# A change to a kernel

A Trainium2 kernel in Tile. Each change is traced through the code before it is run; then its result is given, and at the end why.

## The inputs

From the reference program:

~~~python
D_MODEL = 1024
BATCH = 1
SEQ = 2048
DEPTH = 2
MEM_LEN = 256
MIX_W = D_MODEL
GROUP_W = MIX_W // 4
N_FOX_HEADS = 4
N_SB_HEADS = 4
N_MLA_HEADS = 4
N_MEM_HEADS = 4
HEAD_DIM = GROUP_W // 4
MLA_Q_RANK = 256
MLA_KV_RANK = 128
MLA_NOPE = HEAD_DIM
MLA_ROPE = 32
MLA_V = GROUP_W // N_MLA_HEADS
ROPE_THETA = 10000.0
BLOCK_Q = 128
LN_EPS = 1e-5
RMS_EPS = 1e-6
FOX_FORGET_BIAS_INIT = 3.0
DEEPNORM_ALPHA = (2 * DEPTH) ** 0.25
DEEPNORM_BETA = (8 * DEPTH) ** -0.25
SPLIT_SIZES = (GROUP_W, GROUP_W, GROUP_W, N_FOX_HEADS,
               GROUP_W, GROUP_W, GROUP_W,
               MLA_Q_RANK, MLA_KV_RANK, MLA_ROPE,
               GROUP_W,
               MIX_W)
IN_COLS = sum(SPLIT_SIZES)
kernel_name = 'hybrid_fox_stickbreak_mla_memory_deepnorm'
_drawn_inputs = setup_inputs
def setup_inputs(seed: int = 0) -> dict:
    key = jax.random.key(seed)
    ks = jax.random.split(key, 18)
    f32 = jnp.float32
    nrm = lambda k, shape: jax.random.normal(k, shape, f32)
    return {
        'x': nrm(ks[0], (BATCH, SEQ, D_MODEL)),
        'mem': nrm(ks[1], (BATCH, MEM_LEN, D_MODEL)),
        'ln_in_g': 1.0 + 0.02 * nrm(ks[2], (D_MODEL,)),
        'ln_in_b': 0.02 * nrm(ks[3], (D_MODEL,)),
        'mem_ln_g': 1.0 + 0.02 * nrm(ks[4], (D_MODEL,)),
        'mem_ln_b': 0.02 * nrm(ks[5], (D_MODEL,)),
        'w_in': nrm(ks[6], (DEPTH, D_MODEL, IN_COLS)) * D_MODEL ** -0.5,
        'b_forget': FOX_FORGET_BIAS_INIT + 0.1 * nrm(ks[7], (DEPTH, N_FOX_HEADS)),
        'mla_q_norm_g': 1.0 + 0.02 * nrm(ks[8], (DEPTH, MLA_Q_RANK)),
        'w_mla_q_up': nrm(ks[9], (DEPTH, MLA_Q_RANK, N_MLA_HEADS * (MLA_NOPE + MLA_ROPE))) * MLA_Q_RANK ** -0.5,
        'mla_kv_norm_g': 1.0 + 0.02 * nrm(ks[10], (DEPTH, MLA_KV_RANK)),
        'w_mla_kv_up': nrm(ks[11], (DEPTH, MLA_KV_RANK, N_MLA_HEADS * (MLA_NOPE + MLA_V))) * MLA_KV_RANK ** -0.5,
        'w_mem_kv': nrm(ks[12], (DEPTH, D_MODEL, 2 * GROUP_W)) * D_MODEL ** -0.5,
        'w_out': nrm(ks[13], (DEPTH, MIX_W, D_MODEL)) * (MIX_W ** -0.5 * DEEPNORM_BETA),
        'ln_g': 1.0 + 0.02 * nrm(ks[14], (DEPTH, D_MODEL)),
        'ln_b': 0.02 * nrm(ks[15], (DEPTH, D_MODEL)),
    }
def setup_inputs(seed=0):
    import zlib
    import numpy as np
    out = dict(_drawn_inputs(seed))
    spreads = {}
    factors = {'mem': 3.798,
     'ln_in_g': 2.77,
     'ln_in_b': 2.906,
     'mem_ln_g': 8.0,
     'mem_ln_b': 8.0,
     'b_forget': 64.0,
     'mla_q_norm_g': 8.0,
     'w_mla_q_up': 3.846,
     'mla_kv_norm_g': 8.0,
     'w_mla_kv_up': 3.198,
     'w_mem_kv': 3.494}
    for name, (base, spread) in spreads.items():
        noise = np.random.default_rng([zlib.crc32(name.encode()), seed]).standard_normal(out[name].shape)
        drawn = base * np.exp(spread * noise) if base else spread * noise
        out[name] = __import__('jax').numpy.asarray(drawn.astype(out[name].dtype))
    for name, factor in factors.items():
        out[name] = (out[name] * factor).astype(out[name].dtype)
    return out
~~~

## The kernel

This version passes the check below. Parts that the changes do not touch are left out, as marked.

~~~python
import math
from contextlib import ExitStack
import concourse.bass as bass
import concourse.tile as tile
from concourse import bass_isa, mybir
from concourse.masks import make_identity
from concourse._compat import with_exitstack
F16 = mybir.dt.float16
BF16 = mybir.dt.bfloat16
F32 = mybir.dt.float32
I32 = mybir.dt.int32
AF = mybir.ActivationFunctionType
ALU = mybir.AluOpType
AX = mybir.AxisListType
D = 1024
S = 2048
DEPTH = 2
MEM = 256
P = 128
KC = D // P
NT = S // P
NCH = S // 512
LN_EPS = 1e-5
RMS_EPS = 1e-6
ALPHA = (2 * DEPTH) ** 0.25
HEAD_SCALE = 0.125
MLA_SCALE = 96.0 ** -0.5
EXPM = 0x7F800000
NEG = -1.0e38
C_Q = {"fox": 0, "sb": 772, "mem": 1956}
C_K = {"fox": 256, "sb": 1028}
C_V = {"fox": 512, "sb": 1284}
C_F, C_CQ, C_KR, C_G = 768, 1540, 1924, 2212
E20 = 2.0 ** -20
PAIRS = [("sb", 0), ("sb", 1), ("fox", 0), ("fox", 1), ("mla", 0), ("mla", 1), ("mem", 0), ("mem", 1)]
KCOF = {"fox": 0, "sb": 2, "mla": 4, "mem": 6}
@with_exitstack
def hybrid_kernel(ctx: ExitStack, tc: tile.TileContext, x, mem, ln_in_g, ln_in_b, mem_ln_g, mem_ln_b,
# ... lines 39 to 44 left out
    def pool(name, bufs, space=None):
        if space is None:
            return ctx.enter_context(tc.tile_pool(name=name, bufs=bufs))
        return ctx.enter_context(tc.tile_pool(name=name, bufs=bufs, space=space))
    cp = pool("cp", 1)
    hp = pool("hp", NCH)
    kp = pool("kp", 5)
    vp = pool("vp", 5)
    qp = pool("qp", 2)
    qrp = pool("qrp", 1)
    stp = pool("stp", 2)
    rawp = pool("rawp", 2)
    wp = pool("wp", 4)
    ptp = pool("ptp", 8)
    sbp = pool("sbp", 2)
    phl = pool("phl", 2)
    gp = pool("gp", 1)
    op = pool("op", 1)
    bigp = pool("bigp", 2)
    smp = pool("smp", 6)
    scp = pool("scp", 1)
    ps_s = pool("ps_s", 2, bass.MemoryType.PSUM)
    ps_o = pool("ps_o", 2, bass.MemoryType.PSUM)
    ps_p = pool("ps_p", 2, bass.MemoryType.PSUM)
    dr = pool("dr", 1, bass.MemoryType.DRAM)
    V, A, G, T = nc.vector, nc.scalar, nc.gpsimd, nc.tensor
    dma = nc.sync.dma_start
    dmaT = nc.sync.dma_start_transpose
    uid = [0]
    def nm(s):
        uid[0] += 1
        return f"{s}_{uid[0]}"
    id_bf = cp.tile([P, P], BF16, name="id_bf")
    make_identity(nc, id_bf)
    id_f = cp.tile([P, P], F32, name="id_f")
    make_identity(nc, id_f)
    masks = {}
    for kind, base in (("c", 0), ("s", -1)):
        m = cp.tile([P, P], BF16, name="mask_" + kind)
        G.memset(m, 0.0)
        G.affine_select(m, m, pattern=[[-1, P]], compare_op=ALU.is_ge, fill=NEG, base=base, channel_multiplier=1)
        masks[kind] = m
    one = cp.tile([P, 1], F32, name="one")
    V.memset(one, 1.0)
    sc_all = scp.tile([P, 400], F32, name="sc_all")
    sc_at = [0]
    def sc_tile(n=1):
        sc_at[0] += n
        assert sc_at[0] <= 400
        return sc_all[:, sc_at[0] - n:sc_at[0]]
    def pow2(bound, n=1):
        s, u = sc_tile(n), sc_tile(n)
        V.tensor_scalar(bound, bound, 2.0 ** -90, None, op0=ALU.max)
        V.tensor_scalar(s.bitcast(I32), bound.bitcast(I32), EXPM, EXPM, op0=ALU.bitwise_and, op1=ALU.bitwise_xor)
        V.tensor_scalar(u.bitcast(I32), bound.bitcast(I32), EXPM, None, op0=ALU.bitwise_and)
        V.tensor_scalar(s, s, 2.0 ** 13, None, op0=ALU.mult)
        V.tensor_scalar(u, u, 2.0 ** -14, None, op0=ALU.mult)
        return s, u
    def absmax(dst, src):
        V.tensor_reduce(dst, src, axis=AX.X, op=ALU.max, apply_absolute_value=True)
    def allmax(m, n):
        r = smp.tile([P, 8], F32, name=nm("am"), tag="sm")
        G.partition_all_reduce(r[:, :n], m[:, :n], P, bass_isa.ReduceOp.max)
        return r
    def split(hi, lo, src, s, eng=0):
        A.activation(hi, src, AF.Copy, scale=s)
        V.scalar_tensor_tensor(lo, src, s, hi, op0=ALU.mult, op1=ALU.subtract)
    def wprep(srcs, n=P):
        raws, res = [], []
        m = smp.tile([P, 8], F32, name=nm("wm"), tag="sm")
        for j, src in enumerate(srcs):
            r = rawp.tile([P, KC, n], F32, name=nm("raw"), tag="raw")
            dma(r, src.rearrange("(k p) n -> p k n", p=P))
            absmax(m[:, j:j + 1], r.rearrange("p k n -> p (k n)"))
            raws.append(r)
        if len(srcs) > 1:
            V.tensor_reduce(m[:, 7:8], m[:, :len(srcs)], axis=AX.X, op=ALU.max)
            b = allmax(m[:, 7:8], 1)
        else:
            b = allmax(m, 1)
        s, u = pow2(b[:, 0:1])
        for r in raws:
            w = wp.tile([P, 2, KC, n], F16, name=nm("w"), tag="w")
            split(w[:, 0], w[:, 1], r, s)
            res.append(w)
        return res, s, u
    def bound_gb(g, b, f):
        m = smp.tile([P, 8], F32, name=nm("gb"), tag="sm")
        absmax(m[:, 0:1], g)
        if b is None:
            V.tensor_scalar(m[:, 2:3], m[:, 0:1], f, None, op0=ALU.mult)
        else:
            absmax(m[:, 1:2], b)
            V.tensor_scalar(m[:, 2:3], m[:, 0:1], m[:, 1:2], f, op0=ALU.add, op1=ALU.mult)
        return pow2(m[:, 2:3])
    def rsqrt(v, n):
        y = smp.tile([P, 8], F32, name=nm("ry"), tag="sm")[:, :n]
        t = smp.tile([P, 8], F32, name=nm("rt"), tag="sm")[:, :n]
        V.tensor_scalar(y.bitcast(I32), v.bitcast(I32), 1, None, op0=ALU.logical_shift_right)
        V.tensor_scalar(y.bitcast(I32), y.bitcast(I32), -1.0, float(0x5F3759DF), op0=ALU.mult, op1=ALU.add)
        for _ in range(4):
            V.scalar_tensor_tensor(t, y, 0.5, y, op0=ALU.mult, op1=ALU.mult)
            V.tensor_tensor(t, t, v, op=ALU.mult)
            V.scalar_tensor_tensor(y, t, 1.5, y, op0=ALU.subtract, op1=ALU.mult)
        V.tensor_copy(v, y)
    def load_gb(g, b):
        t = bigp.tile([P, 2, D], F32, name=nm("gb"), tag="big")
        dma(t[:, 0], g.partition_broadcast(P))
        dma(t[:, 1], b.partition_broadcast(P))
        return t
    def layer_norm(xt, gb):
        st = smp.tile([P, 2, 6], F32, name=nm("bst"), tag="bst")
        xv = xt.rearrange("p (a f) -> p a f", a=2)
        for a in range(2):
            V.bn_stats(st[:, a], xv[:, a])
        mv = smp.tile([P, 8], F32, name=nm("mv"), tag="sm")
        V.bn_aggr(mv[:, 0:2], st)
        V.tensor_scalar(mv[:, 2:3], mv[:, 1:2], LN_EPS, None, op0=ALU.add)
        rsqrt(mv[:, 2:3], 1)
        V.tensor_scalar(xt, xt, mv[:, 0:1], mv[:, 2:3], op0=ALU.subtract, op1=ALU.mult)
        G.tensor_tensor(xt, xt, gb[:, 0], op=ALU.mult)
        V.tensor_tensor(xt, xt, gb[:, 1], op=ALU.add)
    def to_T(xt, s, dst_hi, dst_lo):
        h = phl.tile([P, 2, D], F16, name=nm("hl"), tag="phl")
        split(h[:, 0], h[:, 1], xt, s)
        dmaT(dst_hi, h[:, 0])
        dmaT(dst_lo, h[:, 1])
    def mm3(ps, lw, rw, first=True, last=True):
        n = len(lw)
        for k in range(n):
            (lh, ll), (rh, rl) = lw[k], rw[k]
            T.matmul(ps, lh, rh, start=(first and k == 0), stop=False)
            T.matmul(ps, lh, rl, start=False, stop=False)
            T.matmul(ps, ll, rh, start=False, stop=(last and k == n - 1))
    def hilo(ps, s, rows=P, n=512):
        t = stp.tile([P, 2, 512], F16, name=nm("hilo"), tag="hilo")
        A.activation(t[:rows, 0, :n], ps, AF.Copy, scale=s)
        V.scalar_tensor_tensor(t[:rows, 1, :n], ps, s, t[:rows, 0, :n], op0=ALU.mult, op1=ALU.subtract)
        return t
    def k_stack(t, dst, n):
        for h in range(2):
            for a in range(2):
                dma(dst[a * 64:(a + 1) * 64, h, :n], t[h * 64:(h + 1) * 64, a, :n])
    def q_stack(t, dst):
        for h in range(2):
            dma(dst[0:64, h], t[h * 64:(h + 1) * 64])
            dma(dst[64:128, h, 0], t[h * 64:(h + 1) * 64, 1])
            dma(dst[64:128, h, 1], t[h * 64:(h + 1) * 64, 0])
    memTd = dr.tile([P, 2, KC, MEM], F16, name="memTd")
    def mem_prologue():
        gb = load_gb(mem_ln_g, mem_ln_b)
        s, u = bound_gb(gb[:, 0], gb[:, 1], 32.0)
        mt = [ptp.tile([P, KC, MEM], F16, name=nm("memT"), tag="pt") for _ in range(2)]
        for t in range(2):
            xt = rawp.tile([P, D], F32, name=nm("mx"), tag="raw")
            dma(xt, mem[t * P:(t + 1) * P])
            layer_norm(xt, gb)
            to_T(xt, s, mt[0][:, :, t * P:(t + 1) * P], mt[1][:, :, t * P:(t + 1) * P])
        for a in range(2):
            dma(memTd[:, a], mt[a])
        return s, u
    def scores(kind, h, i, b, qs, ks, qr, kr):
        n = min(1024, (i + 1) * P - 1024 * b)
        ps = ps_s.tile([P, 1024], F32, name=nm("s"), tag="s")
# ... lines 209 to 224 left out
        return ps, n
    def emit_T(hl, n, pt, j):
        for a in range(2):
            dmaT(pt[a][:, 0:n // P, j, :], hl[:, a, :n])
    def softmax_tile(kind, h, i, j, qs, ks, qr, kr, fb, sc, nsc, pts):
        sm = smp.tile([P, 8], F32, name=nm("sm"), tag="sm")
        sbt = sbp.tile([P, S], F32, name=nm("sb"), tag="sb")
# ... lines 232 to 248 left out
        for b in range(nb):
            n = min(1024, n_all - 1024 * b)
            src = sbt[:, b * 1024:b * 1024 + n]
            hl = phl.tile([P, 2, 1024], F16, name=nm("hl"), tag="phl")
# ... lines 253 to 255 left out
    def stick_tile(h, i, j, qs, ks, sc, nsc, pts):
        nb = i // 8 + 1
        carry = None
        for b in range(nb - 1, -1, -1):
            ps, n = scores("sb", h, i, b, qs, ks, None, None)
            at = sbp.tile([P, 2, 1024], F32, name=nm("sg"), tag="sb")
            A.activation(at[:, 1, :n], ps[:, :n], AF.Sigmoid, scale=nsc)
            A.activation(at[:, 0, :n], ps[:, :n], AF.Sigmoid, scale=sc)
            keep, w = at[:, 1, :n], at[:, 0, :n]
            V.tensor_tensor_scan(keep[:, ::-1], keep[:, ::-1], keep[:, ::-1],
                                 1.0 if carry is None else carry, op0=ALU.mult, op1=ALU.bypass)
            if carry is None:
                V.tensor_scalar(w[:, n - 1:n], w[:, n - 1:n], 2.0 ** 15, None, op0=ALU.mult)
            else:
                V.tensor_scalar(w[:, n - 1:n], w[:, n - 1:n], carry, 2.0 ** 15, op0=ALU.mult, op1=ALU.mult)
            V.scalar_tensor_tensor(w[:, :n - 1], w[:, :n - 1], 2.0 ** 15, keep[:, 1:n], op0=ALU.mult, op1=ALU.mult)
            if b:
                ct = smp.tile([P, 8], F32, name=nm("cy"), tag="sm")
                V.tensor_copy(ct[:, 0:1], keep[:, 0:1])
                carry = ct[:, 0:1]
            hl = phl.tile([P, 2, 1024], F16, name=nm("hl"), tag="phl")
            G.tensor_scalar(hl[:, 0, :n], w, 1.0, 1.0, op0=ALU.mult, op1=ALU.mult)
            V.tensor_tensor(hl[:, 1, :n], w, hl[:, 0, :n], op=ALU.subtract)
            emit_T(hl, n, pts[b], j)
    def gate_out(o_ps, ncol, og, h):
        tmp = op.tile([64, 512], F32, name=nm("ot"), tag="ot")
        A.copy(tmp[:, :ncol], o_ps[64:128, :ncol])
        V.tensor_tensor(og[h * 64:(h + 1) * 64, :ncol], o_ps[0:64, :ncol], tmp[:, :ncol], op=ALU.add)
    def emit_g(og, sg, ncol, dst):
        V.scalar_tensor_tensor(og[:, :ncol], og[:, :ncol], 2.0 ** -30, sg, op0=ALU.mult, op1=ALU.mult)
        gh = op.tile([P, 2, 512], F16, name=nm("gh"), tag="gh")
        A.copy(gh[:, 0, :ncol], og[:, :ncol])
        V.tensor_tensor(gh[:, 1, :ncol], og[:, :ncol], gh[:, 0, :ncol], op=ALU.subtract)
        dma(dst, gh[:, :, :ncol])
    def layer(l, hT, s_h, u_h, s_m, u_m, ah):
        gd = dr.tile([KC, P, 2, S], F16, name=f"gd{l}")
        qd = dr.tile([2, P, 2, S], F16, name=f"qd{l}")
        kd = dr.tile([2, P, 2, S], F16, name=f"kd{l}")
        rd = dr.tile([2, 64, 2, S], F16, name=f"rd{l}")
        vd = dr.tile([2, NCH, P, 4, 2, P], F16, name=f"vd{l}")
        krd = dr.tile([P, NT, P], F16, name=f"krd{l}")
        fd = dr.tile([4, S], F32, name=f"fd{l}")
        U_G = sc_tile(8)
        W = w_in[l]
        info = {}
        def hops(c, kcs=range(KC)):
            return [(hT[c][:, 0, k, :], hT[c][:, 1, k, :]) for k in kcs]
        def htile(c, t):
            return [(hT[c][:, 0, k, t * P:(t + 1) * P], hT[c][:, 1, k, t * P:(t + 1) * P]) for k in range(KC)]
        def wops(w):
            return [(w[:, 0, k], w[:, 1, k]) for k in range(KC)]
        def S_of(s, u, s_x, u_x):
            S_, U_ = sc_tile(), sc_tile()
            V.tensor_scalar(S_, s, s_x, E20, op0=ALU.mult, op1=ALU.mult)
            V.tensor_scalar(U_, u, u_x, 2.0 ** 20, op0=ALU.mult, op1=ALU.mult)
            return S_, U_
        def latent():
            gqk = bigp.tile([P, 3, P], F32, name=nm("gqk"), tag="big")
            dma(gqk[:, 0:2].rearrange("p a b -> p (a b)"), mla_q_norm_g[l].partition_broadcast(P))
            dma(gqk[:, 2], mla_kv_norm_g[l].partition_broadcast(P))
            s_cq, u_cq = bound_gb(gqk[:, 0:2].rearrange("p a b -> p (a b)"), None, 16.0)
            s_ck, u_ck = bound_gb(gqk[:, 2], None, 16.0)
            V.tensor_scalar(gqk[:, 0:2], gqk[:, 0:2], s_cq, None, op0=ALU.mult)
            V.tensor_scalar(gqk[:, 2], gqk[:, 2], s_ck, None, op0=ALU.mult)
            (w1, w2), s1, u1 = wprep([W[:, C_CQ:C_CQ + P], W[:, C_CQ + P:C_CQ + 2 * P]])
            (w3,), s3, u3 = wprep([W[:, C_CQ + 2 * P:C_CQ + 3 * P]])
            rawt = rawp.tile([P, KC, 36], F32, name=nm("raw"), tag="raw")
            dma(rawt[:, :, 0:32], W[:, C_KR:C_KR + 32].rearrange("(k p) n -> p k n", p=P))
            dma(rawt[:, :, 32:36], W[:, C_F:C_F + 4].rearrange("(k p) n -> p k n", p=P))
            m = smp.tile([P, 8], F32, name=nm("wm"), tag="sm")
# ... lines 326 to 328 left out
            wsm = qrp.tile([P, 2, 800], F16, name=nm("wsm"), tag="qr")
# ... lines 330 to 335 left out
            u_f = sc_tile()
            V.tensor_scalar(u_f, u4, u_h, None, op0=ALU.mult)
            rq = rawp.tile([P, 2, 4, 96], F32, name=nm("raw"), tag="raw")
            dma(rq, w_mla_q_up[l].rearrange("(k p) (h d) -> p k h d", p=P, d=96))
            m = smp.tile([P, 8], F32, name=nm("wm"), tag="sm")
            absmax(m[:, 0:1], rq.rearrange("p k h d -> p (k h d)"))
            b = allmax(m, 1)
            s5, u5 = pow2(b[:, 0:1])
            wq = bigp.tile([P, 2, 2, 2, 256], F16, name=nm("wq"), tag="big")
            for k in range(2):
                for p in range(2):
                    for src, dst in (
                        (rq[:, k, 2 * p:2 * p + 2, 0:64], lambda a: wq[:, a, k, p, 0:128].rearrange("q (h d) -> q h d", h=2)),
                        (rq[:, k, 2 * p:2 * p + 2, 64:96], lambda a: wq[:, a, k, p, 128:192].rearrange("q (h d) -> q h d", h=2)),
                        (rq[:, k, 2 * p:2 * p + 2, 80:96], lambda a: wq[:, a, k, p, 192:256].rearrange("q (h d) -> q h d", h=2)[:, :, 0:16]),
                        (rq[:, k, 2 * p:2 * p + 2, 64:80], lambda a: wq[:, a, k, p, 192:256].rearrange("q (h d) -> q h d", h=2)[:, :, 16:32]),
                    ):
                        split(dst(0), dst(1), src, s5)
            rk = rawp.tile([P, 4, 2, 64], F32, name=nm("raw"), tag="raw")
            dma(rk, w_mla_kv_up[l].rearrange("p (h t d) -> p h t d", h=4, t=2))
            m = smp.tile([P, 8], F32, name=nm("wm"), tag="sm")
# ... lines 357 to 365 left out
            V.tensor_tensor(S_c, S_kn, S_kr, op=ALU.min)
            V.tensor_scalar(a_n, S_c, U_kn, E20, op0=ALU.mult, op1=ALU.mult)
            V.tensor_scalar(a_r, S_c, U_kr, E20, op0=ALU.mult, op1=ALU.mult)
            V.tensor_tensor(sc, U_kn, U_kr, op=ALU.max)
            V.tensor_scalar(sc, sc, U_q, MLA_SCALE, op0=ALU.mult, op1=ALU.mult)
            V.tensor_scalar(nsc, sc, -1.0, None, op0=ALU.mult)
            info["mla"] = (sc, nsc)
            info["mla_v"] = U_kn
            f_all = sbp.tile([4, S], F32, name=nm("fall"), tag="sb")
            for c in range(NCH):
                raw = sbp.tile([P, 4, 420], F32, name=nm("craw"), tag="sb")
                ss = smp.tile([P, 8], F32, name=nm("ss"), tag="sm")
                junk = phl.tile([P, 256], F32, name=nm("junk"), tag="phl")
                for t in range(4):
                    ps = ps_p.tile([P, 512], F32, name=nm("pl"), tag="p")
# ... lines 381 to 393 left out
                cT = [ptp.tile([P, 4, 3, P], F16, name=nm("cT"), tag="pt") for _ in range(2)]
                for t in range(4):
# ... lines 396 to 399 left out
                    hl = phl.tile([P, 2, 384], F16, name=nm("chl"), tag="phl")
# ... lines 401 to 404 left out
                kt = phl.tile([P, 4, P], F16, name=nm("krt"), tag="phl")
                x1, x2 = raw[:, :, 384:400], raw[:, :, 400:416]
                cst = op.tile([P, 2, 4, 16], F32, name=nm("cst"), tag="cst")
# ... lines 408 to 410 left out
                rt = stp.tile([P, 4, 4, 16], F32, name=nm("rrt"), tag="hilo")
# ... lines 412 to 422 left out
                krT = phl.tile([P, 4, P], F16, name=nm("krT"), tag="phl")
                dmaT(krT, kt.rearrange("p t d -> p (t d)"))
                dma(krd[:, 4 * c:4 * c + 4], krT)
                pf = ps_p.tile([P, 512], F32, name=nm("pf"), tag="p")
                for t in range(4):
                    T.transpose(pf[0:4, t * P:(t + 1) * P], raw[:, t, 416:420], id_f)
                A.activation(f_all[:, c * 512:(c + 1) * 512], pf[0:4], AF.Copy, scale=u_f[0:4])
                cs = rawp.tile([P, 512], F32, name=nm("cs"), tag="raw")
                dma(cs, cs_d[:, c * 512:(c + 1) * 512])
                def crow(b):
                    return cT[0][:, :, b, :], cT[1][:, :, b, :]
                for p in range(2):
                    ps = ps_p.tile([P, 512], F32, name=nm("pq"), tag="p")
                    mm3(ps, [(wq[:, 0, k, p, 0:128], wq[:, 1, k, p, 0:128]) for k in range(2)], [crow(0), crow(1)])
                    t = hilo(ps, E20)
                    dma(qd[p, :, :, c * 512:(c + 1) * 512], t)
                    ps = ps_p.tile([P, 512], F32, name=nm("pr"), tag="p")
                    mm3(ps, [(wq[:, 0, k, p, 128:256], wq[:, 1, k, p, 128:256]) for k in range(2)], [crow(0), crow(1)])
                    r1 = op.tile([64, 512], F32, name=nm("r1"), tag="og")
                    r2 = op.tile([64, 512], F32, name=nm("r2"), tag="ot")
# ... lines 443 to 447 left out
                    ps = ps_p.tile([P, 512], F32, name=nm("pk"), tag="p")
# ... lines 449 to 451 left out
                    ps = ps_p.tile([P, 512], F32, name=nm("pv"), tag="p")
                    for t4 in range(4):
                        mm3(ps[:, t4 * P:(t4 + 1) * P], [(cT[0][:, t4, 2], cT[1][:, t4, 2])],
                            [tuple(wk[:, a, 1, 2 * p:2 * p + 2].rearrange("q h d -> q (h d)") for a in range(2))])
                    vt = v_evac(ps)
                    dma(vd[p, c], vt)
            bf = scp.tile([4, 1], F32, name=nm("bf"), tag=nm("bf"))
            dma(bf, b_forget[l].rearrange("(h o) -> h o", o=1))
            A.activation(f_all, f_all, AF.Identity, bias=bf)
            t = sbp.tile([4, S], F32, name=nm("ft"), tag="sb")
            A.activation(t, f_all, AF.Abs)
            A.activation(t, t, AF.Exp, scale=-1.0)
            A.activation(t, t, AF.Ln, bias=1.0)
            V.scalar_tensor_tensor(f_all, f_all, 0.0, t, op0=ALU.min, op1=ALU.subtract)
            V.tensor_tensor_scan(f_all, f_all, f_all, 0.0, op0=ALU.add, op1=ALU.bypass)
            dma(fd, f_all)
        def v_evac(ps):
            vt = vp.tile([P, 4, 2, P], F16, name=nm("v"), tag="v")
            src = ps.rearrange("p (a d) -> p a d", d=64)
            dv = vt.rearrange("p t h d -> p (t h) d")
            A.activation(dv[:, :, 0:64], src, AF.Copy, scale=E20)
            V.scalar_tensor_tensor(dv[:, :, 64:128], src, E20, dv[:, :, 0:64], op0=ALU.mult, op1=ALU.subtract)
            return vt
        def pair(kind, p):
            kc = KCOF[kind] + p
            ks, vs = [], []
            (wg,), sgw, ugw = wprep([W[:, C_G + kc * P:C_G + (kc + 1) * P]])
            S_g, U_g = S_of(sgw, ugw, s_h, u_h)
            u_g = sc_tile()
            V.tensor_scalar(u_g, ugw, u_h, None, op0=ALU.mult)
            fb = [None, None]
            kr = None
            if kind == "mla":
                sc, nsc = info["mla"]
                U_v = info["mla_v"]
                kr = bigp.tile([P, NT, P], F16, name=nm("kr"), tag="big")
                dma(kr, krd)
            else:
                (wq,), sq, uq = wprep([W[:, C_Q[kind] + p * P:C_Q[kind] + (p + 1) * P]])
                S_q, U_q = S_of(sq, uq, s_h, u_h)
                if kind == "mem":
                    (wk,), sk, uk = wprep([w_mem_kv[l][:, p * P:(p + 1) * P]])
                    (wv,), sv, uv = wprep([w_mem_kv[l][:, 256 + p * P:256 + (p + 1) * P]])
                    sx, ux = s_m, u_m
                else:
                    (wk,), sk, uk = wprep([W[:, C_K[kind] + p * P:C_K[kind] + (p + 1) * P]])
                    (wv,), sv, uv = wprep([W[:, C_V[kind] + p * P:C_V[kind] + (p + 1) * P]])
                    sx, ux = s_h, u_h
                S_k, U_k = S_of(sk, uk, sx, ux)
                S_v, U_v = S_of(sv, uv, sx, ux)
                sc, nsc = sc_tile(), sc_tile()
                V.tensor_scalar(sc, U_q, U_k, HEAD_SCALE, op0=ALU.mult, op1=ALU.mult)
                V.tensor_scalar(nsc, sc, -1.0, None, op0=ALU.mult)
            V.tensor_scalar(U_G[:, kc:kc + 1], U_v, U_g, 2.0 ** 15, op0=ALU.mult, op1=ALU.mult)
            if kind == "fox":
                isc = sc_tile()
                V.tensor_scalar(isc, S_q, S_k, -8.0, op0=ALU.mult, op1=ALU.mult)
                for h in range(2):
                    f = bigp.tile([P, S], F32, name=nm("fb"), tag="big")
                    dma(f, fd[2 * p + h:2 * p + h + 1, :].partition_broadcast(P))
                    V.tensor_scalar(f, f, isc, None, op0=ALU.mult)
                    fb[h] = f
            if kind == "mem":
                mT = [ptp.tile([P, KC, MEM], F16, name=nm("memT"), tag="pt") for _ in range(2)]
# ... lines 516 to 518 left out
                ps = ps_p.tile([P, 512], F32, name=nm("pk"), tag="p")
                mm3(ps[:, :MEM], wops(wk), mo)
                t = hilo(ps[:, :MEM], E20, n=MEM)
                km = kp.tile([P, 2, 512], F16, name=nm("k"), tag="k")
                k_stack(t, km, MEM)
                vm = vp.tile([P, 4, 2, P], F16, name=nm("v"), tag="v")
                ps = ps_p.tile([P, 512], F32, name=nm("pv"), tag="p")
                for t in range(2):
                    mm3(ps[:, t * P:(t + 1) * P], [(a[:, t * P:(t + 1) * P], b[:, t * P:(t + 1) * P]) for a, b in mo], wops(wv))
                src = ps[:, :256].rearrange("p (a d) -> p a d", d=64)
                dv = vm.rearrange("p t h d -> p (t h) d")[:, 0:4]
                A.activation(dv[:, :, 0:64], src, AF.Copy, scale=E20)
                V.scalar_tensor_tensor(dv[:, :, 64:128], src, E20, dv[:, :, 0:64], op0=ALU.mult, op1=ALU.subtract)
            for c in range(NCH):
                qs = qp.tile([P, 2, 2, 512], F16, name=nm("q"), tag="q")
                qr = None
                if kind == "mla":
                    sl = slice(c * 512, (c + 1) * 512)
                    kst = kp.tile([P, 2, 512], F16, name=nm("k"), tag="k")
                    qr = qrp.tile([P, 2, 512], F16, name=nm("qr"), tag="qr")
# ... lines 539 to 547 left out
                    vt = vp.tile([P, 4, 2, P], F16, name=nm("v"), tag="v")
# ... lines 549 to 551 left out
                else:
                    if kind != "mem":
                        ps = ps_p.tile([P, 512], F32, name=nm("pk"), tag="p")
                        mm3(ps, wops(wk), hops(c))
                        t = hilo(ps, E20)
                        kst = kp.tile([P, 2, 512], F16, name=nm("k"), tag="k")
                        k_stack(t, kst, 512)
                        ks.append(kst)
                    ps = ps_p.tile([P, 512], F32, name=nm("pq"), tag="p")
                    mm3(ps, wops(wq), hops(c))
                    t = hilo(ps, E20)
                    q_stack(t, qs)
                    if kind != "mem":
                        ps = ps_p.tile([P, 512], F32, name=nm("pv"), tag="p")
                        for t in range(4):
                            mm3(ps[:, t * P:(t + 1) * P], htile(c, t), wops(wv))
                        vs.append(v_evac(ps))
                ps = ps_p.tile([P, 512], F32, name=nm("pg"), tag="p")
                mm3(ps, wops(wg), hops(c))
                sgm = stp.tile([P, 512], F32, name=nm("sgm"), tag="hilo")
                A.activation(sgm, ps, AF.Sigmoid, scale=u_g)
                sg = gp.tile([P, 512], F32, name=nm("sg"), tag="sg")
                V.scalar_tensor_tensor(sg, ps, E20, sgm, op0=ALU.mult, op1=ALU.mult)
                if kind == "mem":
                    og = op.tile([P, 512], F32, name=nm("og"), tag="og")
                    for h in range(2):
                        ps = ps_s.tile([P, 1024], F32, name=nm("s"), tag="s")
# ... lines 579 to 583 left out
                        sm = smp.tile([P, 16], F32, name=nm("smm"), tag="smm")
                        V.tensor_reduce(sm[:, 0:4], psv, axis=AX.X, op=ALU.max)
                        V.tensor_scalar(sm[:, 4:8], sm[:, 0:4], nsc, None, op0=ALU.mult)
                        pe = sbp.tile([P, 4, MEM], F32, name=nm("pe"), tag="sb")
# ... lines 588 to 592 left out
                        hl = phl.tile([P, 2, 1024], F16, name=nm("hl"), tag="phl")
                        for j in range(4):
                            G.tensor_scalar(hl[:, 0, j * MEM:(j + 1) * MEM], pe[:, j], sm[:, 12 + j:13 + j], 1.0, op0=ALU.mult, op1=ALU.mult)
                            V.scalar_tensor_tensor(hl[:, 1, j * MEM:(j + 1) * MEM], pe[:, j], sm[:, 12 + j:13 + j],
                                                   hl[:, 0, j * MEM:(j + 1) * MEM], op0=ALU.mult, op1=ALU.subtract)
                        pt = [ptp.tile([P, 4, 2, P], F16, name=nm("pt"), tag="pt") for _ in range(2)]
                        for a in range(2):
                            dmaT(pt[a].rearrange("p j k q -> p (j k) q"), hl[:, a])
                        o = ps_o.tile([P, 512], F32, name=nm("o"), tag="o")
                        for n, (a, k) in enumerate(((0, 0), (1, 0), (1, 1), (0, 1))):
                            m = 64 if a else 128
                            T.matmul(o[0:m], vm[:, k, h, 0:m], pt[a][:, :, k, :], start=(n == 0), stop=(n == 3))
                        gate_out(o, 512, og, h)
                    emit_g(og, sg, 512, gd[kc, :, :, c * 512:(c + 1) * 512])
                    continue
                for g in (2 * c, 2 * c + 1):
                    og = op.tile([P, 512], F32, name=nm("og"), tag="og")
                    nb = (2 * g + 1) // 8 + 1
                    for h in range(2):
                        pts = [[ptp.tile([P, 8, 2, P], F16, name=nm("pt"), tag="pt") for _ in range(2)] for _ in range(nb)]
                        for j in range(2):
                            i = 2 * g + j
                            if kind == "sb":
                                stick_tile(h, i, j, qs, ks, sc, nsc, pts)
                            else:
                                softmax_tile(kind, h, i, j, qs, ks, qr, kr, fb[h], sc, nsc, pts)
                        o = ps_o.tile([P, 512], F32, name=nm("o"), tag="o")
                        nk = 2 * g + 2
                        seq = [(0, 0)] + [(1, k) for k in range(nk)] + [(0, k) for k in range(1, nk)]
                        for n, (a, k) in enumerate(seq):
                            j0 = 0 if k <= 2 * g else 1
                            m = 64 if a else 128
                            T.matmul(o[0:m, j0 * P:256], vs[k // 4][:, k % 4, h, 0:m],
                                     pts[k // 8][a][:, k % 8, j0:, :].rearrange("p j q -> p (j q)"),
                                     start=(n == 0), stop=(n == len(seq) - 1))
                        gate_out(o, 256, og, h)
                    emit_g(og, sg[:, (g % 2) * 256:(g % 2 + 1) * 256], 256, gd[kc, :, :, g * 256:(g + 1) * 256])
        for idx, (kind, p) in enumerate(PAIRS):
            if idx == 1:
                latent()
            pair(kind, p)
        gb = load_gb(ln_g[l], ln_b[l])
        last = l == DEPTH - 1
        if not last:
            s_n, u_n = bound_gb(gb[:, 0], gb[:, 1], 32.0)
        mx = smp.tile([P, 8], F32, name=nm("wm"), tag="sm")
        for k in range(KC):
            r = rawp.tile([P, D], F32, name=nm("raw"), tag="raw")
            dma(r, w_out[l][k * P:(k + 1) * P, :])
            absmax(mx[:, k:k + 1], r)
        V.tensor_tensor(mx, mx, U_G, op=ALU.mult)
        V.tensor_reduce(mx[:, 0:1], mx, axis=AX.X, op=ALU.max)
        b = allmax(mx, 1)
        s_o, u_o = pow2(b[:, 0:1])
        fk = sc_tile(8)
        V.tensor_scalar(fk, U_G, s_o, None, op0=ALU.mult)
        wo = []
        for k in range(KC):
            r = rawp.tile([P, D], F32, name=nm("raw"), tag="raw")
            dma(r, w_out[l][k * P:(k + 1) * P, :])
            w = ptp.tile([P, 2, D], F16, name=nm("wo"), tag="pt")
            split(w[:, 0], w[:, 1], r, fk[:, k:k + 1])
            wo.append(w)
        hTn = None
        ahn = None
        if not last:
            hTn = [None] * NCH
            ahn = dr.tile([S, D], F32, name=f"ah{l + 1}")
        for c2 in range(8):
            gc = sbp.tile([P, KC, 2, 256], F16, name=nm("gc"), tag="sb")
            for a in range(2):
                dma(gc[:, :, a], gd[:, :, a, c2 * 256:(c2 + 1) * 256].rearrange("k p t -> p k t"))
            for t in range(2):
                tt = c2 * 2 + t
                ps = ps_s.tile([P, 1024], F32, name=nm("y"), tag="s")
# ... lines 668 to 673 left out
                yt = rawp.tile([P, D], F32, name=nm("yt"), tag="raw")
# ... lines 675 to 684 left out
    def finish_h(yt, tt, s, hTn, ahn):
        c, j = tt // 4, tt % 4
        if j == 0:
            hTn[c] = hp.tile([P, 2, KC, 512], F16, name=nm("hT"), tag="hT")
        to_T(yt, s, hTn[c][:, 0, :, j * P:(j + 1) * P], hTn[c][:, 1, :, j * P:(j + 1) * P])
        A.mul(yt, yt, ALPHA)
        dma(ahn[tt * P:(tt + 1) * P, :], yt)
    gb = load_gb(ln_in_g, ln_in_b)
    s_h, u_h = bound_gb(gb[:, 0], gb[:, 1], 32.0)
    hT = [None] * NCH
    ah = dr.tile([S, D], F32, name="ah0")
    for tt in range(NT):
        xt = rawp.tile([P, D], F32, name=nm("xt"), tag="raw")
# ... lines 698 to 705 left out
_INS = ['x', 'mem', 'ln_in_g', 'ln_in_b', 'mem_ln_g', 'mem_ln_b', 'w_in', 'b_forget', 'mla_q_norm_g',
        'w_mla_q_up', 'mla_kv_norm_g', 'w_mla_kv_up', 'w_mem_kv', 'w_out', 'ln_g', 'ln_b']
_OUTS = [((1, 2048, 1024), 'float32')]
def _rope_tables():
    import numpy as np
    half = 16
    inv = (10000.0 ** (-np.arange(half) / half)).astype(np.float32)
    ang = np.arange(S, dtype=np.float32)[:, None] * inv[None, :]
    cos = np.cos(ang.astype(np.float64)).astype(np.float32)
    sin = np.sin(ang.astype(np.float64)).astype(np.float32)
    tok = lambda a: np.ascontiguousarray(a.reshape(NT, P, half).transpose(1, 0, 2))
    c2 = np.concatenate([cos, cos], axis=1).T
    s2 = np.concatenate([-sin, sin], axis=1).T
    return tok(cos), tok(sin), np.ascontiguousarray(np.concatenate([c2, c2, s2, s2], axis=0))
def kernel(**inputs):
# ... lines 721 to 729 left out
    for name, a in named:
        arrays[name] = a
        args.append(nc.dram_tensor(name, a.shape, _mybir.dt.from_np(a.dtype), kind="ExternalInput").ap())
    for i, (shape, dtype) in enumerate(_OUTS):
        dt = _mybir.dt.from_np(_np.dtype(dtype))
        args.append(nc.dram_tensor(f"out_{i}_dram", shape, dt, kind="ExternalOutput").ap())
# ... lines 736 to 741 left out
~~~

## The check

Each version is built for the chip and then run in the instruction-level simulator with its race detector on. The run must end, and the outputs must be finite and agree with the reference within bounds. A version can fail by a data race, a semaphore race, a deadlock, NaN or inf, wrong values, a read of memory that it has not written, or a refusal by the build. The simulator fills memory that was never written with NaN and refuses most reads of bytes that still belong to an earlier tile. Tile gives a tile its slot at its first write; tiles of one tag take their slots in the order in which the code first writes them, while other ready work may be reordered; a deadlock over slots is found when the kernel is built.

## Change 1, to the kernel above

~~~diff
--- before.py
+++ after.py
@@ -52,15 +52,14 @@
     vp = pool("vp", 5)
     qp = pool("qp", 2)
     qrp = pool("qrp", 1)
-    stp = pool("stp", 2)
+    stp = pool("stp", 3)
     rawp = pool("rawp", 2)
     wp = pool("wp", 4)
-    ptp = pool("ptp", 8)
-    sbp = pool("sbp", 2)
+    ptp = pool("ptp", 7)
+    sbp = pool("sbp", 4)
     phl = pool("phl", 2)
-    gp = pool("gp", 1)
+    gp = pool("gp", 2)
     op = pool("op", 1)
-    bigp = pool("bigp", 2)
     smp = pool("smp", 6)
     scp = pool("scp", 1)
     ps_s = pool("ps_s", 2, bass.MemoryType.PSUM)
@@ -148,7 +147,7 @@
             V.scalar_tensor_tensor(y, t, 1.5, y, op0=ALU.subtract, op1=ALU.mult)
         V.tensor_copy(v, y)
     def load_gb(g, b):
-        t = bigp.tile([P, 2, D], F32, name=nm("gb"), tag="big")
+        t = sbp.tile([P, 2, D], F32, name=nm("gb"), tag="sb")
         dma(t[:, 0], g.partition_broadcast(P))
         dma(t[:, 1], b.partition_broadcast(P))
         return t
@@ -161,9 +160,8 @@
         V.bn_aggr(mv[:, 0:2], st)
         V.tensor_scalar(mv[:, 2:3], mv[:, 1:2], LN_EPS, None, op0=ALU.add)
         rsqrt(mv[:, 2:3], 1)
-        V.tensor_scalar(xt, xt, mv[:, 0:1], mv[:, 2:3], op0=ALU.subtract, op1=ALU.mult)
-        G.tensor_tensor(xt, xt, gb[:, 0], op=ALU.mult)
-        V.tensor_tensor(xt, xt, gb[:, 1], op=ALU.add)
+        V.scalar_tensor_tensor(xt, xt, mv[:, 0:1], gb[:, 0], op0=ALU.subtract, op1=ALU.mult)
+        V.scalar_tensor_tensor(xt, xt, mv[:, 2:3], gb[:, 1], op0=ALU.mult, op1=ALU.add)
     def to_T(xt, s, dst_hi, dst_lo):
         h = phl.tile([P, 2, D], F16, name=nm("hl"), tag="phl")
         split(h[:, 0], h[:, 1], xt, s)
@@ -264,28 +262,26 @@
             keep, w = at[:, 1, :n], at[:, 0, :n]
             V.tensor_tensor_scan(keep[:, ::-1], keep[:, ::-1], keep[:, ::-1],
                                  1.0 if carry is None else carry, op0=ALU.mult, op1=ALU.bypass)
-            if carry is None:
-                V.tensor_scalar(w[:, n - 1:n], w[:, n - 1:n], 2.0 ** 15, None, op0=ALU.mult)
-            else:
-                V.tensor_scalar(w[:, n - 1:n], w[:, n - 1:n], carry, 2.0 ** 15, op0=ALU.mult, op1=ALU.mult)
-            V.scalar_tensor_tensor(w[:, :n - 1], w[:, :n - 1], 2.0 ** 15, keep[:, 1:n], op0=ALU.mult, op1=ALU.mult)
+            if carry is not None:
+                G.tensor_scalar(w[:, n - 1:n], w[:, n - 1:n], carry, 1.0, op0=ALU.mult, op1=ALU.mult)
+            G.tensor_tensor(w[:, :n - 1], w[:, :n - 1], keep[:, 1:n], op=ALU.mult)
             if b:
                 ct = smp.tile([P, 8], F32, name=nm("cy"), tag="sm")
                 V.tensor_copy(ct[:, 0:1], keep[:, 0:1])
                 carry = ct[:, 0:1]
             hl = phl.tile([P, 2, 1024], F16, name=nm("hl"), tag="phl")
-            G.tensor_scalar(hl[:, 0, :n], w, 1.0, 1.0, op0=ALU.mult, op1=ALU.mult)
-            V.tensor_tensor(hl[:, 1, :n], w, hl[:, 0, :n], op=ALU.subtract)
+            A.activation(hl[:, 0, :n], w, AF.Copy, scale=2.0 ** 15)
+            V.scalar_tensor_tensor(hl[:, 1, :n], w, 2.0 ** 15, hl[:, 0, :n], op0=ALU.mult, op1=ALU.subtract)
             emit_T(hl, n, pts[b], j)
     def gate_out(o_ps, ncol, og, h):
         tmp = op.tile([64, 512], F32, name=nm("ot"), tag="ot")
         A.copy(tmp[:, :ncol], o_ps[64:128, :ncol])
         V.tensor_tensor(og[h * 64:(h + 1) * 64, :ncol], o_ps[0:64, :ncol], tmp[:, :ncol], op=ALU.add)
     def emit_g(og, sg, ncol, dst):
-        V.scalar_tensor_tensor(og[:, :ncol], og[:, :ncol], 2.0 ** -30, sg, op0=ALU.mult, op1=ALU.mult)
+        G.tensor_tensor(og[:, :ncol], og[:, :ncol], sg, op=ALU.mult)
         gh = op.tile([P, 2, 512], F16, name=nm("gh"), tag="gh")
         A.copy(gh[:, 0, :ncol], og[:, :ncol])
-        V.tensor_tensor(gh[:, 1, :ncol], og[:, :ncol], gh[:, 0, :ncol], op=ALU.subtract)
+        G.tensor_tensor(gh[:, 1, :ncol], og[:, :ncol], gh[:, 0, :ncol], op=ALU.subtract)
         dma(dst, gh[:, :, :ncol])
     def layer(l, hT, s_h, u_h, s_m, u_m, ah):
         gd = dr.tile([KC, P, 2, S], F16, name=f"gd{l}")
@@ -295,6 +291,8 @@
         vd = dr.tile([2, NCH, P, 4, 2, P], F16, name=f"vd{l}")
         krd = dr.tile([P, NT, P], F16, name=f"krd{l}")
         fd = dr.tile([4, S], F32, name=f"fd{l}")
+        fld = dr.tile([4, S], F32, name=f"fld{l}")
+        sgd = dr.tile([KC, P, S], F32, name=f"sgd{l}")
         U_G = sc_tile(8)
         W = w_in[l]
         info = {}
@@ -310,7 +308,8 @@
             V.tensor_scalar(U_, u, u_x, 2.0 ** 20, op0=ALU.mult, op1=ALU.mult)
             return S_, U_
         def latent():
-            gqk = bigp.tile([P, 3, P], F32, name=nm("gqk"), tag="big")
+            lat = sbp.tile([P, S], F32, name=nm("lat"), tag="sb")
+            gqk = lat[:, 1024:1024 + 384].rearrange("p (a b) -> p a b", a=3)
             dma(gqk[:, 0:2].rearrange("p a b -> p (a b)"), mla_q_norm_g[l].partition_broadcast(P))
             dma(gqk[:, 2], mla_kv_norm_g[l].partition_broadcast(P))
             s_cq, u_cq = bound_gb(gqk[:, 0:2].rearrange("p a b -> p (a b)"), None, 16.0)
@@ -341,7 +340,7 @@
             absmax(m[:, 0:1], rq.rearrange("p k h d -> p (k h d)"))
             b = allmax(m, 1)
             s5, u5 = pow2(b[:, 0:1])
-            wq = bigp.tile([P, 2, 2, 2, 256], F16, name=nm("wq"), tag="big")
+            wq = lat.bitcast(F16)[:, 0:2048].rearrange("p (a k c n) -> p a k c n", a=2, k=2, c=2)
             for k in range(2):
                 for p in range(2):
                     for src, dst in (
@@ -371,7 +370,6 @@
             V.tensor_scalar(nsc, sc, -1.0, None, op0=ALU.mult)
             info["mla"] = (sc, nsc)
             info["mla_v"] = U_kn
-            f_all = sbp.tile([4, S], F32, name=nm("fall"), tag="sb")
             for c in range(NCH):
                 raw = sbp.tile([P, 4, 420], F32, name=nm("craw"), tag="sb")
                 ss = smp.tile([P, 8], F32, name=nm("ss"), tag="sm")
@@ -426,7 +424,9 @@
                 pf = ps_p.tile([P, 512], F32, name=nm("pf"), tag="p")
                 for t in range(4):
                     T.transpose(pf[0:4, t * P:(t + 1) * P], raw[:, t, 416:420], id_f)
-                A.activation(f_all[:, c * 512:(c + 1) * 512], pf[0:4], AF.Copy, scale=u_f[0:4])
+                fl = stp.tile([4, 512], F32, name=nm("fl"), tag="hilo")
+                A.activation(fl, pf[0:4], AF.Copy, scale=u_f[0:4])
+                dma(fld[:, c * 512:(c + 1) * 512], fl)
                 cs = rawp.tile([P, 512], F32, name=nm("cs"), tag="raw")
                 dma(cs, cs_d[:, c * 512:(c + 1) * 512])
                 def crow(b):
@@ -455,6 +455,16 @@
                             [tuple(wk[:, a, 1, 2 * p:2 * p + 2].rearrange("q h d -> q (h d)") for a in range(2))])
                     vt = v_evac(ps)
                     dma(vd[p, c], vt)
+        def v_evac(ps):
+            vt = vp.tile([P, 4, 2, P], F16, name=nm("v"), tag="v")
+            src = ps.rearrange("p (a d) -> p a d", d=64)
+            dv = vt.rearrange("p t h d -> p (t h) d")
+            A.activation(dv[:, :, 0:64], src, AF.Copy, scale=E20)
+            V.scalar_tensor_tensor(dv[:, :, 64:128], src, E20, dv[:, :, 0:64], op0=ALU.mult, op1=ALU.subtract)
+            return vt
+        def forget():
+            f_all = sbp.tile([4, S], F32, name=nm("fall"), tag="sb")
+            dma(f_all, fld)
             bf = scp.tile([4, 1], F32, name=nm("bf"), tag=nm("bf"))
             dma(bf, b_forget[l].rearrange("(h o) -> h o", o=1))
             A.activation(f_all, f_all, AF.Identity, bias=bf)
@@ -465,26 +475,29 @@
             V.scalar_tensor_tensor(f_all, f_all, 0.0, t, op0=ALU.min, op1=ALU.subtract)
             V.tensor_tensor_scan(f_all, f_all, f_all, 0.0, op0=ALU.add, op1=ALU.bypass)
             dma(fd, f_all)
-        def v_evac(ps):
-            vt = vp.tile([P, 4, 2, P], F16, name=nm("v"), tag="v")
-            src = ps.rearrange("p (a d) -> p a d", d=64)
-            dv = vt.rearrange("p t h d -> p (t h) d")
-            A.activation(dv[:, :, 0:64], src, AF.Copy, scale=E20)
-            V.scalar_tensor_tensor(dv[:, :, 64:128], src, E20, dv[:, :, 0:64], op0=ALU.mult, op1=ALU.subtract)
-            return vt
+        U_g, U_V = [None] * KC, [None] * KC
+        def gate(kc):
+            (wg,), sgw, ugw = wprep([W[:, C_G + kc * P:C_G + (kc + 1) * P]])
+            U_g[kc] = S_of(sgw, ugw, s_h, u_h)[1]
+            u_g = sc_tile()
+            V.tensor_scalar(u_g, ugw, u_h, None, op0=ALU.mult)
+            def chunk(c):
+                ps = ps_p.tile([P, 512], F32, name=nm("pg"), tag="p")
+                mm3(ps, wops(wg), hops(c))
+                sgm = stp.tile([P, 512], F32, name=nm("sgm"), tag="hilo")
+                A.activation(sgm, ps, AF.Sigmoid, scale=u_g)
+                V.scalar_tensor_tensor(sgm, ps, 2.0 ** -50, sgm, op0=ALU.mult, op1=ALU.mult)
+                dma(sgd[kc, :, c * 512:(c + 1) * 512], sgm)
+            return chunk
         def pair(kind, p):
             kc = KCOF[kind] + p
             ks, vs = [], []
-            (wg,), sgw, ugw = wprep([W[:, C_G + kc * P:C_G + (kc + 1) * P]])
-            S_g, U_g = S_of(sgw, ugw, s_h, u_h)
-            u_g = sc_tile()
-            V.tensor_scalar(u_g, ugw, u_h, None, op0=ALU.mult)
             fb = [None, None]
             kr = None
             if kind == "mla":
                 sc, nsc = info["mla"]
                 U_v = info["mla_v"]
-                kr = bigp.tile([P, NT, P], F16, name=nm("kr"), tag="big")
+                kr = sbp.tile([P, NT, P], F16, name=nm("kr"), tag="sb")
                 dma(kr, krd)
             else:
                 (wq,), sq, uq = wprep([W[:, C_Q[kind] + p * P:C_Q[kind] + (p + 1) * P]])
@@ -502,12 +515,15 @@
                 sc, nsc = sc_tile(), sc_tile()
                 V.tensor_scalar(sc, U_q, U_k, HEAD_SCALE, op0=ALU.mult, op1=ALU.mult)
                 V.tensor_scalar(nsc, sc, -1.0, None, op0=ALU.mult)
-            V.tensor_scalar(U_G[:, kc:kc + 1], U_v, U_g, 2.0 ** 15, op0=ALU.mult, op1=ALU.mult)
+            U_V[kc] = U_v
             if kind == "fox":
                 isc = sc_tile()
                 V.tensor_scalar(isc, S_q, S_k, -8.0, op0=ALU.mult, op1=ALU.mult)
+                if p == 0:
+                    forget()
+                    info["fb"] = [sbp.tile([P, S], F32, name=nm("fb"), tag="sb") for _ in range(2)]
                 for h in range(2):
-                    f = bigp.tile([P, S], F32, name=nm("fb"), tag="big")
+                    f = info["fb"][h]
                     dma(f, fd[2 * p + h:2 * p + h + 1, :].partition_broadcast(P))
                     V.tensor_scalar(f, f, isc, None, op0=ALU.mult)
                     fb[h] = f
@@ -529,6 +545,7 @@
                 dv = vm.rearrange("p t h d -> p (t h) d")[:, 0:4]
                 A.activation(dv[:, :, 0:64], src, AF.Copy, scale=E20)
                 V.scalar_tensor_tensor(dv[:, :, 64:128], src, E20, dv[:, :, 0:64], op0=ALU.mult, op1=ALU.subtract)
+            g0 = gate(kc) if kind == "sb" and p == 0 else None
             for c in range(NCH):
                 qs = qp.tile([P, 2, 2, 512], F16, name=nm("q"), tag="q")
                 qr = None
@@ -566,12 +583,10 @@
                         for t in range(4):
                             mm3(ps[:, t * P:(t + 1) * P], htile(c, t), wops(wv))
                         vs.append(v_evac(ps))
-                ps = ps_p.tile([P, 512], F32, name=nm("pg"), tag="p")
-                mm3(ps, wops(wg), hops(c))
-                sgm = stp.tile([P, 512], F32, name=nm("sgm"), tag="hilo")
-                A.activation(sgm, ps, AF.Sigmoid, scale=u_g)
+                if g0 is not None:
+                    g0(c)
                 sg = gp.tile([P, 512], F32, name=nm("sg"), tag="sg")
-                V.scalar_tensor_tensor(sg, ps, E20, sgm, op0=ALU.mult, op1=ALU.mult)
+                dma(sg, sgd[kc, :, c * 512:(c + 1) * 512])
                 if kind == "mem":
                     og = op.tile([P, 512], F32, name=nm("og"), tag="og")
                     for h in range(2):
@@ -600,8 +615,8 @@
                             dmaT(pt[a].rearrange("p j k q -> p (j k) q"), hl[:, a])
                         o = ps_o.tile([P, 512], F32, name=nm("o"), tag="o")
                         for n, (a, k) in enumerate(((0, 0), (1, 0), (1, 1), (0, 1))):
-                            m = 64 if a else 128
-                            T.matmul(o[0:m], vm[:, k, h, 0:m], pt[a][:, :, k, :], start=(n == 0), stop=(n == 3))
+                            r0, r1 = (64 * k, 64 * k + 64) if a else (0, 128)
+                            T.matmul(o[r0:r1], vm[:, k, h, 0:r1 - r0], pt[a][:, :, k, :], start=(n == 0), stop=(n == 3))
                         gate_out(o, 512, og, h)
                     emit_g(og, sg, 512, gd[kc, :, :, c * 512:(c + 1) * 512])
                     continue
@@ -621,16 +636,23 @@
                         seq = [(0, 0)] + [(1, k) for k in range(nk)] + [(0, k) for k in range(1, nk)]
                         for n, (a, k) in enumerate(seq):
                             j0 = 0 if k <= 2 * g else 1
-                            m = 64 if a else 128
-                            T.matmul(o[0:m, j0 * P:256], vs[k // 4][:, k % 4, h, 0:m],
+                            r0, r1 = (64 * (k % 2), 64 * (k % 2) + 64) if a else (0, 128)
+                            T.matmul(o[r0:r1, j0 * P:256], vs[k // 4][:, k % 4, h, 0:r1 - r0],
                                      pts[k // 8][a][:, k % 8, j0:, :].rearrange("p j q -> p (j q)"),
                                      start=(n == 0), stop=(n == len(seq) - 1))
                         gate_out(o, 256, og, h)
                     emit_g(og, sg[:, (g % 2) * 256:(g % 2 + 1) * 256], 256, gd[kc, :, :, g * 256:(g + 1) * 256])
         for idx, (kind, p) in enumerate(PAIRS):
             if idx == 1:
+                for kc in (0, 1, 3, 4, 5, 6, 7):
+                    ch = gate(kc)
+                    for c in range(NCH):
+                        ch(c)
+            if idx == 2:
                 latent()
             pair(kind, p)
+        for kc in range(KC):
+            V.tensor_scalar(U_G[:, kc:kc + 1], U_V[kc], U_g[kc], 2.0 ** 15, op0=ALU.mult, op1=ALU.mult)
         gb = load_gb(ln_g[l], ln_b[l])
         last = l == DEPTH - 1
         if not last:
@@ -650,7 +672,8 @@
         for k in range(KC):
             r = rawp.tile([P, D], F32, name=nm("raw"), tag="raw")
             dma(r, w_out[l][k * P:(k + 1) * P, :])
-            w = ptp.tile([P, 2, D], F16, name=nm("wo"), tag="pt")
+            w = (ptp.tile([P, 2, D], F16, name=nm("wo"), tag="pt") if k < 6 else
+                 wp.tile([P, 2, D], F16, name=nm("wo"), tag="w"))
             split(w[:, 0], w[:, 1], r, fk[:, k:k + 1])
             wo.append(w)
         hTn = None
~~~

### Trace

1. Hunks in order.
 - Pools: stp 2→3, ptp 8→7, sbp 2→4, gp 1→2, bigp removed.
 - `load_gb`: tag "big" → "sb".
 - `layer_norm`: two fused V ops replace V, G, V.
 - `stick_tile`: the `2.0 ** 15` factor moves from `w` to the split; products go to G, the hi half to A.
 - `emit_g`: 2^-30 dropped, two ops on G.
 - DRAM: new `fld`, `sgd`.
 - `latent`: `gqk` and `wq` become views of one tile `lat` (tag "sb"); `f_all` goes through `fld`.
 - `v_evac` moved; new `forget`, `gate`; `U_G` filled at the end.
 - fox: `fb` tiles shared by both pairs. mla: `kr` in tag "sb".
 - Gate chunks go through `sgd`.
 - PV matmuls: low terms go to rows 0:64 or 64:128 of `o`.
 - `latent` moves from idx 1 to idx 2; gates run at idx 1.
 - `wo[6]`, `wo[7]` use tag "w".

2. Space, per partition. "sb" tiles are at most 8192 B: `[P, S]` F32 is 8192, `[P, 2, D]` F32 8192, `gc` 8·2·256·2 = 8192, `craw` 4·420·4 = 6720, `kr` 16·128·2 = 4096. So sbp gains 16384 B. bigp held two 8192 B slots (`fb`), losing 16384. stp gains 2048, gp gains 2048, ptp loses one 4096 B tile. The net change is 0 bytes, and PSUM is untouched.

3. Is any "big" user left? `load_gb`, `gqk`, `wq`, `kr` and `fb` are all rewritten; no printed line names `bigp`.

4. `lat`: do the views overlap? `gqk` is F32 columns 1024..1407, bytes 4096..5631. `wq` is F16 elements 0..2047, bytes 0..4095. They are disjoint. `wq` has 2·2·2·256 = 2048 elements, and the last axis is written at 0:128, 128:192 and, in two 16-wide parts per head, 192:256, so nothing read by the slices 0:128 and 128:256 is unwritten.

5. "sb" slots, 4 of them. In latent: `lat` plus one `raw` per chunk, at most 3 slots to rotate. At fox p=0: first writes run `f_all`, `t`, `fb0`, `fb1`. `fb0` is loaded from `fd`, which needs `f_all`; four slots hold all four, and the slots of `lat` and the last `craw` are freed by work already earlier. Then `fb0`, `fb1` stay through fox p=1 and `sbt` rotates over two slots, the number it had before. Does the p=1 reload wait on p=0's readers? It is `dma(f, fd[...])` on the same tile, a tracked write after read; those readers do not need p=1. In mla, `kr` takes one and `sbt` three. At the layer end `gb` takes one and `gc` rotates over three. No cycle appears.

6. "pt" with 7 slots. With nb = 2 one head needs 4 live tiles; the next head takes 3 at once and its fourth waits for the earlier head's PV matmuls, which depend only on earlier transposes. In the mem pair two `memT` plus two `pt` fit. `wo` takes 6.

7. "w" with 4 slots. In sb p=0: `wq`, `wk`, `wv`, then `g0`'s `wg`, four live to the last chunk. At idx 1 each `gate(kc)` needs one, released after its four chunks. latent holds `w1, w2, w3`. `wo[6]` and `wo[7]` are `[P, 2, 1024]` F16, 4096 B, the size of a `w` tile, and follow the mem pair's last use. That closes.

8. Who writes `sgd[kc]` before it is read? KCOF gives sb 2,3; fox 0,1; mla 4,5; mem 6,7. Pair sb p=0 has kc = 2, written by `g0(c)` just above `dma(sg, sgd[kc, ...])` in the same chunk. The idx 1 loop covers `(0, 1, 3, 4, 5, 6, 7)`, before any other pair. All eight are present; the DRAM tile orders write and read.

9. `fld` and `fd`: `latent()` writes four 512-column pieces of `fld` at idx 2, then `pair("fox", 0)` calls `forget()`, which loads all of it, and writes `fd` before `fb` is read. `v_evac` is bound before any pair runs, so latent's call resolves. `u_f[0:4]` scaling is kept.

10. `U_G`: `U_V[kc]` is set in each pair and `U_g[kc]` in each gate, all eight before the final loop. The scalars live in distinct columns of `sc_all`; per gate the columns remain 2+2+1, so the 400 count is unchanged from the passing code's allocations. The formula keeps 2^15.

11. Gate scale: before, `sg = ps·2^-20·sigmoid` and `og·2^-30·sg`. Now 2^-50 is folded in F32, then `og·sg`. The product is equal and in range. `ps` is the only PSUM input of that V op. `emit_g`'s G operands `og`, `sg`, `gh` are SBUF, as GpSimd requires. The F32 minus F16 to F16 subtract on G is an ordinary fp32 path.

12. `stick_tile`: last column before was w·carry·2^15, others w·2^15·keep[next]. Now w·carry (or w) and w·keep[next], and both halves apply 2^15 once: `A.activation(..., scale=2.0 ** 15)` and `V.scalar_tensor_tensor(..., 2.0 ** 15, hl[:, 0, :n], ...)`. The largest is 32768, inside F16. G writes columns 0..n-2 and n-1 separately, no overlap; `w` in place is elementwise at the same index; A and V wait on both by tracked dependencies. `carry` is replaced only after G's use is traced.

13. `layer_norm`: (x−mean)·g, then ·rstd + b; the same value. `mv[:, 2:3]` is ready after `rsqrt`.

14. PV matmuls. Does adding V-hi × P-lo into rows 64:128 alter the result? V columns 0:64 are hi, 64:128 lo; rows 0:64 hold hi·Phi, rows 64:128 lo·Phi, and `gate_out` adds both halves. A term placed in either half counts once. Is the bit state right? The first item is (0,0), `start`, rows 0:128, columns 0:256 (j0 = 0); the Trainium skill's PSUM page says it clears and sets the bits over all written quadrants, so later matmuls accumulate. For g=0, nk=2: (0,0), (1,0) rows 0:64, (1,1) rows 64:128 columns 128:256, (0,1). For g=7 the pattern is the same with 16 blocks. The last item is k = nk−1, columns 128:256, as before. In mem the order is (0,0),(1,0),(1,1),(0,1), both halves again covered by start.

15. Is output partition 64 legal? M = 64 and lhsT has K = 128, so the tile is (0, 64). The tensor engine page of the Trainium skill takes the column from the output's start partition, at 0/32/64/96. Could two column tiles collide in the bank? The PSUM page says different column tiles may access one bank on disjoint partitions, and PSUM writes land in issue order. The suspicion closes.

16. stp 3 and gp 2: `fl` `[4, 512]` F32 is 2048 B, the tag's size. `sgm` is written in place, then sent out; its release waits on that DMA.

17. Left out: the latent, softmax_tile and score bodies, and the tail of `hybrid_kernel`. No unseen line is relied on, beyond the unchanged names `gqk`, `wq` keeping their shapes.

18. Weighing: no fault is found. The riskiest new access is the accumulation into `o[64:128]`; it closes on the first full-height `start` matmul and `gate_out` summing both halves. The next risk is the four-slot "sb" tag at fox p=0, which just fits. The forecast is a pass.

Verdict before the run: it passes the check (chance of passing: 83 in 100).

### Result

The version passed the check.

## Why change 1 passed

A near version deadlocked:

~~~text
DeadlockException: Deadlock detected!
Tile cst_3333_23632 (needed by I-23633, InstDMACopy from kernel.py::406) is waiting for a slot of tag 'cst' of pool 'op' (bufs=1); all of that tag's slots are held by cst_3291_23046.
Tile gc_2471_16625 (needed by I-16626, InstDMACopy from kernel.py::680) is waiting for a slot of tag 'sb' of pool 'sbp' (bufs=4); all of that tag's slots are held by gb_2396_16022, gc_2424_16110, gc_2440_16282, gc_2455_16453.
Tile sg_2674_18441 (needed by I-18442, InstDMACopy from kernel.py::585) is waiting for a slot of tag 'sg' of pool 'gp' (bufs=2); all of that tag's slots are held by sg_2568_17709, sg_2621_18051.
[cut]
~~~

From that version to this one:

~~~diff
--- before.py
+++ after.py
@@ -482,5 +482,5 @@
             u_g = sc_tile()
             V.tensor_scalar(u_g, ugw, u_h, None, op0=ALU.mult)
-            for c in range(NCH):
+            def chunk(c):
                 ps = ps_p.tile([P, 512], F32, name=nm("pg"), tag="p")
                 mm3(ps, wops(wg), hops(c))
@@ -489,4 +489,5 @@
                 V.scalar_tensor_tensor(sgm, ps, 2.0 ** -50, sgm, op0=ALU.mult, op1=ALU.mult)
                 dma(sgd[kc, :, c * 512:(c + 1) * 512], sgm)
+            return chunk
         def pair(kind, p):
             kc = KCOF[kind] + p
@@ -545,4 +546,5 @@
                 A.activation(dv[:, :, 0:64], src, AF.Copy, scale=E20)
                 V.scalar_tensor_tensor(dv[:, :, 64:128], src, E20, dv[:, :, 0:64], op0=ALU.mult, op1=ALU.subtract)
+            g0 = gate(kc) if kind == "sb" and p == 0 else None
             for c in range(NCH):
                 qs = qp.tile([P, 2, 2, 512], F16, name=nm("q"), tag="q")
@@ -582,4 +584,6 @@
                             mm3(ps[:, t * P:(t + 1) * P], htile(c, t), wops(wv))
                         vs.append(v_evac(ps))
+                if g0 is not None:
+                    g0(c)
                 sg = gp.tile([P, 512], F32, name=nm("sg"), tag="sg")
                 dma(sg, sgd[kc, :, c * 512:(c + 1) * 512])
@@ -641,6 +645,8 @@
         for idx, (kind, p) in enumerate(PAIRS):
             if idx == 1:
-                for kc in range(KC):
-                    gate(kc)
+                for kc in (0, 1, 3, 4, 5, 6, 7):
+                    ch = gate(kc)
+                    for c in range(NCH):
+                        ch(c)
             if idx == 2:
                 latent()
@@ -667,5 +673,6 @@
             r = rawp.tile([P, D], F32, name=nm("raw"), tag="raw")
             dma(r, w_out[l][k * P:(k + 1) * P, :])
-            w = ptp.tile([P, 2, D], F16, name=nm("wo"), tag="pt")
+            w = (ptp.tile([P, 2, D], F16, name=nm("wo"), tag="pt") if k < 6 else
+                 wp.tile([P, 2, D], F16, name=nm("wo"), tag="w"))
             split(w[:, 0], w[:, 1], r, fk[:, k:k + 1])
             wo.append(w)
~~~

The tightest place is `wo`: eight tiles are appended, and the loop over `c2` that consumes them begins only after all eight exist. With `ptp` cut to 7, eight "pt" tiles cannot all be live. The line that keeps it right is `wp.tile([P, 2, D], F16, name=nm("wo"), tag="w")` for k of 6 and 7. That leaves six in "pt" and two in "w", which has four slots of 4096 B, exactly the size of a `wo` tile, and no later user in the layer.

The near version put all eight in "pt". The eighth waits for a slot that only the output loop frees, and that loop needs the eighth. The printed message names the blocked consumers: `gb` and three `gc` hold all four "sb" slots, and `gc_2471_16625` waits. The `sg` and `cst` lines are likely layer 1 work stuck behind. The "pt" line itself is likely in the cut part. The rule, slots of a tag against tiles live at once, comes from the code.

The earlier kernel was protected by `ptp` of 8.

The near version also read `sgd[2]` in pair sb 0 before the idx 1 gates wrote it (not run). `g0(c)` above that read closes it here.

On a chip. No chip run of this version is shown, and a pass in the simulator leaves that open.

The trace in hindsight. The forecast was right. Steps 6 and 7 decided it: "`wo` takes 6" of 7 "pt" slots, and `wo[6]`, `wo[7]` match a `w` tile's 4096 B. They did not say that all eight must be live together. Step 8 closed the `sgd` order. Recounted: 16384 B moved from `bigp` to `sbp`, net 0; gate columns 2+2+1; 2^-20 times 2^-30 is 2^-50; nk is 2 at g=0 and 16 at g=7. No count in the steps is false. Step 18 ranked PSUM rows 64:128 and the fox "sb" slots above `wo`, the place where the near version broke. The result settles those two doubts for build and simulator only. Step 5 rested partly on left-out lines of `latent` and `softmax_tile`, so step 17's "No unseen line is relied on" claims too much.

To carry over. When a change cuts a pool's `bufs`, recount every tag user whose tiles are all appended to a list before a later loop reads them, here eight `wo` against 7 slots. When a value moves to a DRAM buffer filled in a separate pass, check that the first reader does not run ahead of that pass.
